# A change to a kernel

A Trainium2 kernel in raw Bass. Each change is traced through the code before it is run; then its result is given, and at the end why.

## The inputs

From the reference program:

~~~python
D_MODEL = 1024
BATCH = 1
SEQ = 512
DEPTH = 2
N_MIXERS = 2
N_A_LAYERS = (DEPTH + 1) // 2
N_B_LAYERS = DEPTH // 2
EPS = 1e-6
HG_HEADS = 6
HG_KDIM = 128
HG_VDIM = 128
HG_CHUNK = 64
HG_F = HG_HEADS * HG_KDIM
HG_V = HG_HEADS * HG_VDIM
MLA_HEADS = 6
MLA_Q_LORA = 384
MLA_KV_LORA = 256
MLA_NOPE = 128
MLA_ROPE = 64
MLA_QK = MLA_NOPE + MLA_ROPE
MLA_VDIM = 128
ROPE_THETA = 10000.0
Q_BLOCK = 128
MEM_LEN = 256
MEM_HEADS = 4
MEM_HDIM = 64
MEM_W = MEM_HEADS * MEM_HDIM
MIX_W = 768
OUT_W = MIX_W + MEM_W
HG_IN_W = 2 * HG_F + 2 * HG_V + MEM_W
MLA_IN_W = MLA_Q_LORA + MLA_KV_LORA + MLA_ROPE + MEM_W
D_FF = 2816
CONV_W = 3
DEPTH_2 = 1
CTX_LEN = 256
GRID_W = 64
W_CONV = 512
W_FNO = 512
N_FGROUPS = 4
N_HEADS = 8
HEAD_DIM = 64
W_ATTN = N_HEADS * HEAD_DIM
WIN_H = 8
WIN_W = 16
Q_BLOCK_W = 16
K_BLOCK_W = 2 * WIN_W
N_BRANCH = 3
NEG_INF = -1e30
D_IN = 4 * W_CONV + 2 * W_FNO + 4 * W_ATTN + N_BRANCH * D_MODEL
KV_LO = 4 * W_CONV + 2 * W_FNO + W_ATTN
def setup_inputs(seed=0):
    out = dict(first_inputs(seed))
    for name, value in second_inputs(seed + 1).items():
        if name != "x":
            out[name + "_2"] = value
    return out
def setup_inputs(seed=0):
    import zlib
    import numpy as np
    out = dict(_drawn_inputs(seed))
    spreads = {}
    factors = {'mix_norm_g': 3.416,
     'ffn_norm_g': 2.847,
     'mem_norm_g': 8.0,
     'mem_q_norm_g': 8.0,
     'mem_k_norm_g': 8.0,
     'conv_b': 2.941,
     'hg_lb_logits': 2.729,
     'hg_out_norm_g': 4.768,
     'mla_qa_norm_g': 8.0,
     'mla_kva_norm_g': 8.0,
     'mla_q_norm_g': 8.0,
     'mla_k_norm_g': 8.0,
     'ctx_2': 8.0,
     'c_ctx_2': 3.944,
     'norm_g_2': 5.454,
     'b_ada_2': 8.0,
     'b_in_2': 8.0,
     'b_conv_2': 64.0,
     'rpb_2': 200.0,
     'w_br_c_2': 2.769}
    for name, (base, spread) in spreads.items():
        noise = np.random.default_rng([zlib.crc32(name.encode()), seed]).standard_normal(out[name].shape)
        drawn = base * np.exp(spread * noise) if base else spread * noise
        out[name] = __import__('jax').numpy.asarray(drawn.astype(out[name].dtype))
    for name, factor in factors.items():
        out[name] = (out[name] * factor).astype(out[name].dtype)
    return out
~~~

## The kernel

This version passes the check below. Parts that the changes do not touch are left out, as marked.

~~~python
from contextlib import ExitStack
import numpy as np
import concourse.bass as bass
from concourse import mybir
from concourse.alu_op_type import AluOpType as ALU
F32, F32R, U32, I32 = mybir.dt.float32, mybir.dt.float32r, mybir.dt.uint32, mybir.dt.int32
ACT = mybir.ActivationFunctionType
AX = mybir.AxisListType.X
P, T, D, KC = 128, 512, 1024, 8
NMEM = 256
FF = 2816
FC = FF // P
HH = 6
# ... lines 14 to 17 left out
KCS = [0, 8, 24, 32]
S_Z0 = 0
S_M = S_Z0 + 6
S_Z0B = S_M + 4
S_O0 = S_Z0B + 7
# ... lines 23 to 25 left out
S_UQ = S_Z1 + 4
S_O1 = S_UQ + 6
# ... lines 28 to 35 left out
S_F = S_BA + 2
# ... lines 37 to 65 left out
        self.eng, self.sem, self.n = eng, sem, 0
# ... lines 67 to 70 left out
def build(nc, dr, out):
# ... lines 72 to 74 left out
    def at(name, off, shape, dt=F32):
# ... lines 76 to 92 left out
    tb = [scr[:, 2, :], scr[:, 3, :]]
    rstd4 = scr[:, 0, :]
    def w(name, kb, shape, dt=F32):
        return at(name, WORK + int(kb * KB), shape, dt)
# ... lines 97 to 102 left out
    memT = w("memT", 60, [P, KC, NMEM])
    msq = w("msq", 68, [P, 3, NMEM])
    mtok = w("mtok", 76, [P, 2, D])
    sqx, rstd2 = w("sqx", 76, [P, T]), w("rstd2", 78, [P, T])
    hq, hk, hb, hgate = (w(n, k, [P, HH, T]) for n, k in (("hq", 0), ("hk", 12), ("hb", 24), ("hgate", 36)))
    hv = w("hv", 48, [P, 4, HH * P])
    hA = w("hA", 60, [P, HH, T])
    qm0 = w("qm0", 72, [P, 2, T])
    km0 = w("km0", 84, [P, 2, NMEM])
    vm0 = w("vm0", 86, [P, 2, NMEM])
    hkT = hk[:].rearrange("p h (c k) -> p h c k", k=P)
    hS = w("hS", 24, [P, 3, HH, P])
# ... lines 115 to 121 stand in the diff
    lh, ll = w("lh", 52, [P, 5, T], F32R), w("ll", 62, [P, 5, T], F32R)
    cosT, sinT = w("cosT", 72, [P, T]), w("sinT", 74, [P, T])
    mv = at("mv", HR, [P, 4, HH * P])
    prm = [at("prm0", HR + 12 * KB, [P, 2, T]), w("prm1", 12, [P, 2, T])]
# ... lines 126 to 130 left out
    oh1, ol1 = w("oh1", 16, [P, HH, T], F32R), w("ol1", 34, [P, HH, T], F32R)
# ... lines 132 to 162 left out
    ps = nc.alloc_psum_tensor("ps", [P, 8, T], F32)
    def cc(name, a=0, n=None):
        return con[:, COFF[name] + a:COFF[name] + a + (n or dict(CON)[name])]
    def vv(name, j=0, n=1):
        return vec[:, VOFF[name] + j:VOFF[name] + j + n]
    nmx, sm, rc = small[:, 0:4], small[:, 4:8], small[:, 8:12]
# ... lines 169 to 176 left out
    with ExitStack() as ctx:
        def sem(name):
            return ctx.enter_context(nc.semaphore(name))
        raw_ready = [sem("raw_ready0"), sem("raw_ready1")]
        hi_ready, lo_ready = sem("hi_ready"), sem("lo_ready")
        used = sem("used")
        emptied = sem("emptied")
        x_in = [sem(f"x_in{i}") for i in range(4)]
        v_in, c_in, k_in, m_in = (sem(n) for n in ("v_in", "c_in", "k_in", "m_in"))
        tr, ev = sem("tr"), sem("ev")
        sq_ready, sq_added, sum_ready, rstd_ready = sem("sq_ready"), sem("sq_added"), sem("sum_ready"), sem("rstd_ready")
        msq_ready, msq_added = sem("msq_ready"), sem("msq_added")
        nx_hi, nx_lo, f_sc = sem("nx_hi"), sem("nx_lo"), sem("f_sc")
        t_ready, thi_ready, split_done = sem("t_ready"), sem("thi_ready"), sem("split_done")
        yn_ready, hn_sq, hn_mm, hn_rstd, hn_done = (sem(n) for n in ("yn_ready", "hn_sq", "hn_mm", "hn_rstd", "hn_done"))
        ch_act, ch_dve = sem("ch_act"), sem("ch_dve")
# ... lines 193 to 205 stand in the diff
        pos_in, rp_d, rp_a, rot_mm, rot_rd = (sem(n) for n in ("pos_in", "rp_d", "rp_a", "rot_mm", "rot_rd"))
        nl_hi, nl_lo, krs, tok_mm, v_ev = (sem(n) for n in ("nl_hi", "nl_lo", "krs", "tok_mm", "v_ev"))
        tok_ready = sem("tok_ready")
        m_mm, m_ev, m_sq, m_rs, m_gain, m_rp = (sem(n) for n in ("m_mm", "m_ev", "m_sq", "m_rs", "m_gain", "m_rp"))
        g_sc, g_mx, g_ex, g_pn, g_tp, g_pt, g_pv = (sem(n) for n in ("g_sc", "g_mx", "g_ex", "g_pn", "g_tp", "g_pt", "g_pv"))
        q_act = sem("q_act")
        ctx_in, b_in, dft_in = sem("ctx_in"), sem("b_in"), sem("dft_in")
        vt_c, vt_tr, vt_ev = sem("vt_c"), sem("vt_tr"), sem("vt_ev")
        df_mm, df_ev, df_w = sem("df_mm"), sem("df_ev"), sem("df_w")
        half_used, half_taken = sem("half_used"), sem("half_taken")
# ... lines 216 to 233 stand in the diff
        def spread(x, h):
            return x.to_broadcast([P, 3 * T // (2 * h), h])
        def rst(r):
            return rstd if r % 2 == 0 else rstd2[:]
        def sqbuf(i):
            return sqacc if i % 2 == 0 else sqx[:]
# ... lines 240 to 246 left out
        def place(pr, k):
            return FLAT.index((pr, k))
        def taken(pr, k):
            return sum(j not in (5, 6, 8) for _, j in FLAT[:place(pr, k) + 1])
        def finished(pr, k):
# ... lines 252 to 260 stand in the diff
        def _(sp):
            def load_x(q):
                sp.dma_start(xtok[:, :, 256 * q:256 * q + 256],
                             dr["x"].rearrange("a (t p) d -> p (a t) d", p=P)[:, :, 256 * q:256 * q + 256]).then_inc(x_in[q], 16)
            def load(s, src):
                if s >= 2:
                    sp.wait_ge(lo_ready, s - 1)
                wd = src.shape[1]
                sp.dma_start(wraw[:, s % 2, 0:wd], src).then_inc(raw_ready[s % 2], 16)
            def load_many(s0, n, dram):
# ... lines 271 to 275 left out
                with sp.Fori(0, (n - i0) // 2) as i:
                    for u in range(2):
                        s = s0 + i0 + u
                        src = dram[bass.ds(2 * i + (i0 + u), 1), :, :].rearrange("a p n -> (a p) n")
                        sp.wait_ge(lo_ready, 2 * i + (s - 1))
                        sp.dma_start(wraw[:, s % 2, 0:wd], src).then_inc(raw_ready[s % 2], 16)
# ... lines 282 to 287 left out
            with sp.Fori(0, (S_O0 - 3) // 2) as i:
                for u in range(2):
                    src = dr["w0"][bass.ds(2 * i + (2 + u), 1), :, :].rearrange("a p n -> (a p) n")
# ... lines 291 to 307 left out
        def _(pe):
            mm = nc.tensor.matmul
            def three(o, wsl, asl, K, moving_w=False):
                for k in range(K):
                    for n, (a, b) in enumerate(((0, 0), (0, 1), (1, 0))):
                        l, r = (wsl(a, k), asl(b, k)) if not moving_w else (asl(b, k), wsl(a, k))
                        last = mm(o, l, r, start=(k == 0 and n == 0), stop=(k == K - 1 and n == 2))
                return last
            def wv(par, cols, width=256, off=0, n=P):
                return lambda a, k: (whi, wlo)[a][:, par, k * cols + off:k * cols + off + n]
            def hv_(k0=0):
                return lambda a, k: (hh, hl)[a][:, k0 + k, :]
            def first_slot(S, q, ready=split_done, act=None, order=range(8)):
                x = act or hv_()
                pe.wait_ge(lo_ready, S + 1)
                for j, k in enumerate(order):
                    pe.wait_ge(ready, q + j + 1)
                    for b in range(2):
                        o, w_ = ps[:, 2 * (S % 2) + b, :], wv(S % 2, 256, off=b * P)
# ... lines 327 to 369 left out
            def plain(par, act=None, K=8):
                a = act or hv_()
                for b in range(2):
                    last = three(ps[:, 2 * par + b, :], wv(par, 256, off=b * P), a, K)
                return last
# ... lines 375 to 390 left out
                    last = nc.tensor.transpose(ps[:, 4 + n % 2, tt * P:(tt + 1) * P], xtok[:, tt, n * P:(n + 1) * P], cc("ident"))
                last.then_inc(tr, 1)
            def norm_sum(n):
# ... lines 394 to 396 left out
                mm(ps[:, 7, :], cc("ones"), tb[1], start=False, stop=True).then_inc(sum_ready, 1)
            def out_slots(S, q, early=False, act=None, order=range(8)):
                x = act or hv_()
                def body(par):
                    return plain(par, x)
                pe.wait_ge(emptied, S - 1 if early else S)
                first_slot(S, q, act=x, order=order)
                slot_loop(S + 1, 2, body, early=early)
                s = S + 3
                pe.wait_ge(emptied, s - 1)
                pe.wait_ge(lo_ready, s + 1)
# ... lines 408 to 413 stand in the diff
                pe.wait_ge(lo_ready, s + 1)
                plain(s % 2).then_inc(used, 1)
            first_slot(S_Z0, 0, nx_lo)
            norm_sum(0)
            pe.wait_ge(m_in, 16)
            for n in range(4):
                pe.wait_ge(ev, 8 + n - 1)
                for j in range(4):
                    k, mt = 2 * n + j // 2, j % 2
                    last = nc.tensor.transpose(ps[:, 4 + n % 2, j * P:(j + 1) * P], mtok[:, mt, k * P:(k + 1) * P], cc("ident"))
# ... lines 424 to 429 left out
            mm(ps[:, 4, 0:NMEM], cc("ones"), msq[:, 2, :], start=True, stop=True).then_inc(sum_ready, 1)
# ... lines 431 to 443 left out
                nc.tensor.transpose(ps[:, 5, 48 + tt:49 + tt], rstdn[0:1, tt * P:(tt + 1) * P], cc("ident")[0:1, 0:1])
# ... lines 445 to 449 left out
                def act(a, k):
                    return (mh, ml)[a][l][:, k, :]
# ... lines 452 to 468 left out
            def hn_sums(r, mats):
                if r >= 2:
                    pe.wait_ge(hn_rstd, r - 1)
                for j, m in enumerate(mats):
                    i = HN_AT[r] + j
                    pe.wait_ge(hn_sq, i + 1)
                    lhs, rhs = m(i)
                    mm(ps[:, 4 + r % 2, :], lhs, rhs, start=(j == 0), stop=(j == len(mats) - 1)).then_inc(hn_mm, 1)
            def whole(name):
                return lambda i: (cc(name), sqbuf(i))
# ... lines 479 to 487 left out
            pe.wait_ge(emptied, S_Z0B + 3)
            for k in range(8):
                for hf in range(2):
# ... lines 491 to 495 left out
                    for h in range(3 * hf, 3 * hf + 3):
                        for c in range(4):
# ... lines 498 to 501 left out
                            elif k < 7:
                                mm(ps[0:64, h, t], hk[:, h, t], hq[:, h, t], start=True, stop=True)
                                last = mm(ps[64:128, h, u], hk[:, h, u], hq[:, h, u], start=True, stop=True)
                            else:
                                last = mm(ps[0:64, h, u], hk[:, h, t], hq[:, h, u], start=True, stop=True)
                    last.then_inc(lv_mm, 1)
                s, b = S_Z0B + 3 + k // 2, k % 2
                if b == 0:
                    pe.wait_ge(emptied, s)
                    pe.wait_ge(lo_ready, s + 1)
                last = three(ps[:, 6 + b, :], wv(s % 2, 256, off=b * P), hv_(), 8)
# ... lines 513 to 587 stand in the diff
                with pe.Fori(0, 4) as i:
                    for n in range(2):
                        s = S_D + 2 * n
                        pe.wait_ge(emptied, 4 * i + (s - 2))
                        for hf in range(2):
                            pe.wait_ge(lo_ready, 4 * i + (s + hf + 1))
# ... lines 594 to 601 left out
                            last.then_inc(used, 1)
# ... lines 603 to 605 left out
            pe.wait_ge(lo_ready, S_Z1 + 2)
            plain((S_Z1 + 1) % 2).then_inc(used, 1)
# ... lines 608 to 610 left out
            pe.wait_ge(lo_ready, S_Z1 + 3)
            plain(S_Z1 % 2).then_inc(used, 1)
# ... lines 613 to 620 left out
            def job(pr, k):
# ... lines 622 to 646 left out
                elif k < 7:
                    for a_ in range(2):
                        tt = 2 * (k - 5) + a_
# ... lines 650 to 667 left out
                        last = nc.tensor.transpose(ps[:, bank, x * P:(x + 1) * P], rstd4[:, x * P:(x + 1) * P], cc("ident"))
# ... lines 669 to 674 left out
            def step_scores(n):
                if n < 8:
                    hp, t = n // 4, slice(n % 4 * P, n % 4 * P + P)
# ... lines 678 to 691 left out
            def step_pv(n):
                if n < 8:
                    hp, t = n // 4, slice(n % 4 * P, n % 4 * P + P)
# ... lines 695 to 701 left out
                if i == 0:
                    pe.wait_ge(t_ready, Q_Y1 + 2 * pr + 2)
# ... lines 704 to 710 left out
            hn_sums(H_C1 + 1, [whole("ones")] * 2)
            pe.wait_ge(m_gain, 1)
            mm(ps[:, 6, :], cc("rot"), z1[:, 7, :], start=True, stop=True).then_inc(rot_mm, 1)
            pe.wait_ge(emptied, S_Z1 + 4)
            pe.wait_ge(hn_done, H_QM1 + 2)
            step_scores(0).then_inc(g_sc, 1)
            pe.wait_ge(hn_rstd, H_C1 + 2)
# ... lines 718 to 736 stand in the diff
                        job(pr, k)
                if n:
                    for e in range(2):
# ... lines 740 to 742 left out
                        for c in range(chunks(n - 1)):
                            last = nc.tensor.transpose(ps[:, 4 + e, c * P:(c + 1) * P], prm[(n - 1) % 2][:, e, c * P:(c + 1) * P], cc("ident"))
                        last.then_inc(g_tp, 1)
                if n >= 17:
# ... lines 747 to 753 stand in the diff
                        pe.wait_ge(m_ev, taken(n // 4 - 1, 11))
                        pe.wait_ge(m_rp, 2 * (n // 4) + 2)
                    step_scores(n + 1).then_inc(g_sc, 1)
                if n:
# ... lines 758 to 775 stand in the diff
                if n >= 2:
                    pe.wait_ge(ev, 12 + n - 1)
                for j in range(4):
                    k, mt = 2 * n + j // 2, j % 2
                    last = nc.tensor.transpose(ps[:, 4 + n % 2, j * P:(j + 1) * P], ctok[:, mt, k * P:(k + 1) * P], cc("ident"))
# ... lines 781 to 784 left out
            slot_loop(S_QKV, 2, plain, q=Q_H2)
            ctx_tr(2)
            ctx_tr(3)
            pe.wait_ge(lo_ready, S_QKV + 3)
            pe.wait_ge(emptied, S_QKV + 1)
            plain(S_QKV % 2).then_inc(used, 1)
            pe.wait_ge(msq_added, 16)
            mm(ps[:, 6, 0:NMEM], cc("ones"), csq[:, 2, :], start=True, stop=True).then_inc(sum_ready, 1)
            def kv_ctx(par):
                pe.wait_ge(split_done, Q_CTX + 8)
# ... lines 795 to 803 left out
            for u in range(2):
# ... lines 805 to 809 left out
                for j in (2 * u, 2 * u + 1):
                    pe.wait_ge(vt_c, j + 1)
                    for q in range(3):
# ... lines 813 to 815 left out
                        for i in range(4 if q < 2 else 2):
                            src = vtmp[:, j % 2, (4 * q + i) * P:(4 * q + i + 1) * P] if q < 2 else wvc[:, j, i * P:(i + 1) * P]
                            last = nc.tensor.transpose(ps[:, 6 + n % 2, i * P:(i + 1) * P], src, cc("ident"))
                        last.then_inc(vt_tr, 1)
            def win_scores(p):
                cb, hp = p // 4, p % 4
# ... lines 822 to 831 left out
            def win_pv(p):
                cb, hp = p // 4, p % 4
# ... lines 834 to 853 left out
                            last = nc.tensor.transpose(ps[:, 6 + e, c * P:(c + 1) * P], pr2[:, e, c * P:(c + 1) * P], cc("ident"))
# ... lines 855 to 920 left out
                    last = nc.tensor.transpose(ps[:, k % 2, tt * P:(tt + 1) * P], yT[:, k, tt * P:(tt + 1) * P], cc("ident"))
                last.then_inc(y_tr, 1)
        @block.gpsimd
        def _(pool):
# ... lines 925 to 990 left out
            def bias(p):
                cb, hp = p // 4, p % 4
                off = (0, -8, -8, -16)[cb] + 16
# ... lines 994 to 1010 left out
        def _(act):
# ... lines 1012 to 1030 left out
            def conv_upto(n):
                while state["conv"] <= min(n, NS - 1):
                    conv(state["conv"])
                    state["conv"] += 1
            def hi(dst, src=None, wd=T):
                q = state["q"]
                act.wait_ge(t_ready, q + 1)
                A(dst, (src if src is not None else tb[q % 2])[:, 0:wd], ACT.Copy).then_inc(thi_ready, 1)
                state["q"] += 1
# ... lines 1040 to 1093 left out
            def hn_sq_(r, tiles):
                for j, (wait, x) in enumerate(tiles):
                    i = HN_AT[r] + j
                    if wait:
                        wait()
                    if i >= 2:
                        act.wait_ge(hn_mm, i - 1)
                    A(sqbuf(i), x, ACT.Square).then_inc(hn_sq, 1)
            def hn_ln(r, scale, eps):
                act.wait_ge(hn_mm, HN_AT[r + 1])
                if r >= 2:
                    act.wait_ge(hn_done, r - 1)
                link(A(rst(r), ps[:, 4 + r % 2, :], ACT.Ln, bias=eps, scale=scale))
                A(rst(r), rst(r), ACT.Exp, scale=-0.5).then_inc(hn_rstd, 1)
            def hn_pipe(items):
                for n in range(len(items) + 1):
                    if n < len(items):
                        items[n][1]()
                    if n:
                        r, _, scale, eps, then = items[n - 1]
                        hn_ln(r, scale, eps)
                        if then:
                            then()
            for l in range(2):
                conv_upto(S_M + 2 * l + 2)
                hn_sq_(H_KM + l, [(lambda: act.wait_ge(emptied, S_M + 2 * l + 1), (km0, km1)[l][:].rearrange("p a b -> p (a b)"))])
                conv_upto(S_M + 2 * l + 3)
            for l in range(2):
                hn_ln(H_KM + l, 1.0 / 64, cc("e1"))
            act.wait_ge(g_dve, 1)
# ... lines 1124 to 1170 stand in the diff
                for j in range(4):
                    conv_upto(S + j + 1)
                    for k in (2 * j, 2 * j + 1):
                        i = 8 * n + k
# ... lines 1175 to 1181 left out
                        A(tb[k % 2], xT[:, k, :], ACT.Square).then_inc(sq_ready, 1)
# ... lines 1183 to 1186 left out
            def ffn_up(S, layer):
# ... lines 1188 to 1191 left out
                with act.Fori(0, 11) as i:
                    for u in range(2):
# ... lines 1194 to 1197 left out
                        for ab in range(2):
# ... lines 1199 to 1201 left out
                            A(scr[:, 2 * u + ab, :], ps[:, 2 * par + ab, :], ACT.Identity, bias=vec[:, bass.ds(2 * i + col, 1)],
                              scale=vec[:, bass.ds(2 * i + wc, 1)]).then_inc(f_acc, 1)
# ... lines 1204 to 1274 left out
            def job(pr, k):
                if k in (5, 6):
# ... lines 1277 to 1281 left out
                    for a in range(2):
                        tt = 2 * (k - 5) + a
                        last = A(mv[:, tt, pr * 256:(pr + 1) * 256], ps[:, FB + place(pr, k) % 2, 256 * a:256 * a + 256], ACT.Copy,
                                 scale=rtok[:, tt:tt + 1])
# ... lines 1286 to 1444 left out
        def _(dve):
            V = nc.vector
            TT, TS, STT = V.tensor_tensor, V.tensor_scalar, V.scalar_tensor_tensor
            link = Chain(dve, ch_dve)
            state = {"q": 0, "pend": None}
            def flush():
                if state["pend"] is None:
                    return
                q, src, dh, dl = state["pend"]
                dve.wait_ge(thi_ready, q + 1)
                TT(dl, src, dh.bitcast(F32), ALU.subtract).then_inc(split_done, 1)
                state["pend"] = None
            def split(emit, dh, dl, src=None, wd=T):
                q = state["q"]
                t = (src if src is not None else tb[q % 2])[:, 0:wd]
                if q >= 2:
                    dve.wait_ge(split_done, q - 1)
                emit(t).then_inc(t_ready, 1)
                state["q"] += 1
                flush()
                state["pend"] = (q, t, dh, dl)
# ... lines 1466 to 1500 left out
            def copy(dst, src):
                return TS(dst, src, 1.0, None, ALU.mult)
            def hn_apply(r, ops):
                dve.wait_ge(hn_rstd, r + 1)
                for n, (dst, src, g) in enumerate(ops):
                    ins = STT(out=dst, in0=src, scalar=g, in1=rst(r), op0=ALU.mult, op1=ALU.mult)
                ins.then_inc(hn_done, 1)
            def take_z0(s):
# ... lines 1509 to 1515 left out
                else:
                    dst, n = (hq, 0) if j < 3 else (hk, 6) if j < 6 else (qm0, 18) if j < 10 else (hgate, 20)
# ... lines 1518 to 1586 left out
            dve.wait_ge(g_act, 3)
            for k in range(8):
                for hf in range(2):
                    dve.wait_ge(lv_mm, 2 * k + hf + 1)
                    if k == 0:
# ... lines 1592 to 1596 left out
                        STT(out=q, in0=q, scalar=SC, in1=hb[:, 3 * hf:3 * hf + 3, :], op0=ALU.mult, op1=ALU.mult).then_inc(lv_q, 1)
# ... lines 1598 to 1601 left out
                    right = pairs(hq, hf, h)[:, :, h:2 * h]
# ... lines 1603 to 1605 left out
                    src = ps[:, 3 * hf:3 * hf + 3, :].rearrange("p a t -> p (a t)").rearrange("p (c g t) -> p c g t", c=12, t=2 * h)[:, :, :, h:2 * h]
                    dst = hA[:, 3 * hf:3 * hf + 3, :].rearrange("p a t -> p (a t)").rearrange("p (c g t) -> p c g t", c=12, t=2 * h)[:, :, :, h:2 * h]
                    V.copy_predicated(dst, msk.unsqueeze(1).to_broadcast([P, 12, n, h]), src).then_inc(lv_cp, 1)
                if k % 2:
# ... lines 1610 to 1619 stand in the diff
                        ins = STT(out=hS[:, c, n, :], in0=hS[:, c - 1, n, :], scalar=chunk_decay[:, n * 4 + c:n * 4 + c + 1], in1=kvp,
                                  op0=ALU.mult, op1=ALU.add)
# ... lines 1622 to 1669 stand in the diff
                dve.wait_ge(raw_ready[s % 2], 16 * (s // 2 + 1))
                V.tensor_copy(whi[:, s % 2, :], wraw[:, s % 2, :]).then_inc(hi_ready, 1)
            sq_count = {S_O0 + 5: 16, S_D0 + 17: 24, S_O1 + 5: 32, S_D1 + 17: 40}
            def out_proj(S, n, gate=None, nx=None, g=None):
# ... lines 1674 to 1691 left out
                dve.wait_ge(half_used, n // 2 + 1)
# ... lines 1693 to 1823 left out
            V.tensor_copy(identr[:], cc("ident"))
# ... lines 1825 to 1882 left out
            B_AX, B_AB, B_AC, B_AZ, B_FU, B_FZ, B_Q, B_K, B_V, B_CZ, B_GA, B_GF, B_GC = 0, 4, 8, 12, 16, 20, 24, 28, 32, 36, 40, 48, 56
# ... lines 1884 to 2142 left out
def kernel(**inputs):
# ... lines 2144 to 2147 left out
    for name, a in layout({k: np.asarray(v) for k, v in inputs.items()}).items():
        a = np.ascontiguousarray(a)
        arrays["in_" + name] = a
        dr[name] = nc.dram_tensor("in_" + name, a.shape, mybir.dt.from_np(a.dtype), kind="ExternalInput").ap()
# ... lines 2152 to 2154 left out
~~~

## The check

Each version is built for the chip and then run in the instruction-level simulator with its race detector on. The run must end, and the outputs must be finite and agree with the reference within bounds. A version can fail by a data race, a semaphore race, a deadlock, NaN or inf, wrong values, a read of memory that it has not written, or a refusal by the build. The simulator fills memory that was never written with NaN and refuses most reads of bytes that still belong to an earlier tile.

## Change 1, to the kernel above

~~~diff
--- before.py
+++ after.py
@@ -115,7 +115,8 @@
     oh0, ol0 = w("oh0", 36, [P, KC, T], F32R), w("ol0", 60, [P, KC, T], F32R)
     gh = w("gh", 0, [P, FC, T], F32R)
     gl = w("gl", 44, [P, FC, T], F32R)
-    pr0, pt0 = w("pr0", 0, [P, 3, T]), [w("pt00", 12, [P, 4, T]), w("pt01", 24, [P, 4, T])]
+    prm0 = [w(f"prm0{i}", 80 + 2 * i, [P, 2, NMEM]) for i in range(2)]
+    ptm0 = w("ptm0", 14, [P, 2, 2, P])
     z1 = w("z1", 0, [P, 8, T])
     mqn, mqr, mkn, mkr = (w("mqn", 16, [P, HH, T]), w("mqr", 28, [P, 3, T]), w("mkn", 34, [P, HH, T]),
                           w("mkr", 46, [P, 3, T]))
@@ -193,13 +194,14 @@
         f_acc, f_tap, f_conv, f_silu, f_g, f_hi, f_lo = (sem(n) for n in ("f_acc", "f_tap", "f_conv", "f_silu", "f_g", "f_hi", "f_lo"))
         g_act, g_dve = sem("g_act"), sem("g_dve")
         lv_k, lv_q, lv_t, lv_mm, lv_cp = (sem(n) for n in ("lv_k", "lv_q", "lv_t", "lv_mm", "lv_cp"))
-        st_tr, st_tc, st_kv, st_s = (sem(n) for n in ("st_tr", "st_tc", "st_kv", "st_s"))
-        ho_mm, ho_cp = sem("ho_mm"), sem("ho_cp")
+        st_tr, st_ta, st_td, st_kv, st_s = (sem(n) for n in ("st_tr", "st_ta", "st_td", "st_kv", "st_s"))
+        ho_mm, ho_u, ho_sq, ho_sum, ho_rs = (sem(n) for n in ("ho_mm", "ho_u", "ho_sq", "ho_sum", "ho_rs"))
+        y_t, y_hi, y_lo = sem("y_t"), sem("y_hi"), sem("y_lo")
+        e_sc, e_mx, e_ex, e_pn, e_tp, e_pa, e_pd, e_pv = (
+            sem(n) for n in ("e_sc", "e_mx", "e_ex", "e_pn", "e_tp", "e_pa", "e_pd", "e_pv"))
         ada_in = [sem(f"ada_in{i}") for i in range(3)]
         cs_zero = sem("cs_zero")
         ada_used, ada_cs, ada_row, ada_t, mod_ready = (sem(n) for n in ("ada_used", "ada_cs", "ada_row", "ada_t", "mod_ready"))
-        sc_ready, mx_ready, ex_ready, pn_ready, tp_ready, pt_ready, pv_done, o_read = (
-            sem(n) for n in ("sc_ready", "mx_ready", "ex_ready", "pn_ready", "tp_ready", "pt_ready", "pv_done", "o_read"))
         bm_ready, ctx_used = sem("bm_ready"), sem("ctx_used")
         w_sc, w_mx, w_ex, w_pn, w_tp, w_pt, w_pv, w_o = (
             sem(n) for n in ("w_sc", "w_mx", "w_ex", "w_pn", "w_tp", "w_pt", "w_pv", "w_o"))
@@ -216,18 +218,16 @@
         y_tr, y_ev, out_done = sem("y_tr"), sem("y_ev"), sem("out_done")
         block = ctx.enter_context(nc.Block())
         Q_MEM = 0
-        Q_Y0 = Q_MEM + 16
-        Q_Y1 = Q_Y0 + 8
+        Q_Y1 = Q_MEM + 16
         Q_H2 = Q_Y1 + 8
         Q_CTX = Q_H2 + 8
         Q_BC = Q_CTX + 8
         Q_BA = Q_BC + 4
         Q_BF = Q_BA + 4
         Q_M2 = Q_BF + 4
-        A_M0, G_M0 = 0, 0
         W_FILL = S_QKV + 7
-        H_KM, H_HG, H_QM0, H_QM1, H_C1 = 0, 2, 8, 10, 12
-        HN_IN = [1] * 12 + [3, 2]
+        H_KM, H_QM0, H_QM1, H_C1 = 0, 2, 4, 6
+        HN_IN = [1] * 6 + [3, 2]
         HN_AT = [sum(HN_IN[:i]) for i in range(len(HN_IN) + 1)]
         def pairs(x, hf, h):
             return x[:, 3 * hf:3 * hf + 3, :].rearrange("p a t -> p (a t)").rearrange("p (g t) -> p g t", t=2 * h)
@@ -252,9 +252,6 @@
             return sum(j not in (2, 6) for _, j in FLAT[:place(pr, k) + 1])
         def chunks(n):
             return 2 if n < 8 else (n - 8) % 4 + 1
-        def units(kind):
-            if kind == "mem":
-                return [(2, h // 2, h % 2 == 1 and tt == 3) for h in range(4) for tt in range(4)]
         def fill_bank(m):
             return ps[:, m % 3, :]
         @block.sync
@@ -408,6 +405,32 @@
                 for b in range(2):
                     three(ps[:, 2 * (s % 2) + b, :], wv(s % 2, 256, off=b * P),
                           x, 8).then_inc((half_used, used)[b], 1)
+            def out_part(s, j0, j1, order, ready, q, act):
+                for j in range(j0, j1):
+                    k = order[j]
+                    pe.wait_ge(ready, q + j + 1)
+                    for b in range(2):
+                        o, w_ = ps[:, 2 * (s % 2) + b, :], wv(s % 2, 256, off=b * P)
+                        mm(o, w_(0, k), act(0, k), start=(j == 0), stop=False)
+                        mm(o, w_(0, k), act(1, k), start=False, stop=False)
+                        last = mm(o, w_(1, k), act(0, k), start=False, stop=(j == 7))
+                return last
+            def out_rest(S, order, ready, q, act):
+                pe.wait_ge(lo_ready, S + 2)
+                out_part(S + 1, 0, 2, order, ready, q, act)
+                out_part(S, 6, 8, order, ready, q, act).then_inc(used, 1)
+                out_part(S + 1, 2, 8, order, ready, q, act).then_inc(used, 1)
+                pe.wait_ge(emptied, S + 1)
+                pe.wait_ge(lo_ready, S + 3)
+                plain(S % 2, act).then_inc(used, 1)
+                pe.wait_ge(emptied, S + 2)
+                pe.wait_ge(lo_ready, S + 4)
+                s = S + 3
+                for b in range(2):
+                    three(ps[:, 2 * (s % 2) + b, :], wv(s % 2, 256, off=b * P), act, 8).then_inc((half_used, used)[b], 1)
+            Y0_ORDER = (0, 1, 2, 3, 4, 6, 5, 7)
+            def y0_act(a, k):
+                return (oh0, ol0)[a][:, k, :]
             def mid_slot(s):
                 if s > 1:
                     pe.wait_ge(emptied, s - 1)
@@ -513,75 +536,100 @@
                 if b:
                     last.then_inc(used, 1)
             pe.wait_ge(lv_cp, 16)
-            for n in range(HH):
+            for j in range(2):
+                hn_sums(H_QM0 + j, [whole("b64")])
+            def key_transposes(n):
                 pe.wait_ge(lv_k, 13 + n // 3)
                 if n >= 2:
-                    pe.wait_ge(st_tc, n - 1)
+                    pe.wait_ge((st_ta, st_td)[n % 2], n // 2)
                 for c in range(3):
                     last = nc.tensor.transpose(ps[:, n % 2, c * P:(c + 1) * P], hk[:, n, c * P:(c + 1) * P], cc("ident"))
                 last.then_inc(st_tr, 1)
-            for n in range(HH):
-                pe.wait_ge(st_tc, n + 1)
+            def key_values(n):
+                pe.wait_ge((st_ta, st_td)[n % 2], n // 2 + 1)
                 if n >= 2:
                     pe.wait_ge(st_s, n - 1)
+                else:
+                    pe.wait_ge(emptied, S_O0)
                 for c in range(3):
-                    last = mm(ps[:, 2 + n % 2, c * P:(c + 1) * P], hkT[:, n, c, :], hv[:, c, n * P:(n + 1) * P],
+                    last = mm(ps[:, 6 + n % 2, c * P:(c + 1) * P], hkT[:, n, c, :], hv[:, c, n * P:(n + 1) * P],
                               start=True, stop=True)
                 last.then_inc(st_kv, 1)
-            for h in range(HH):
-                if h == 0:
-                    pe.wait_ge(st_tc, HH)
+            def head_out(h):
                 pe.wait_ge(st_s, h + 1)
                 if h >= 2:
-                    pe.wait_ge(ho_cp, h - 1)
+                    pe.wait_ge(ho_u, h - 1)
+                    pe.wait_ge(ho_sq, h - 1)
                 for c in range(4):
                     t = slice(c * P, (c + 1) * P)
-                    last = mm(ps[:, h % 2, t], hv[:, c, h * P:(h + 1) * P], hA[:, h, t], start=True, stop=(c == 0))
+                    last = mm(ps[:, 2 + h % 2, t], hv[:, c, h * P:(h + 1) * P], hA[:, h, t], start=True, stop=(c == 0))
                     if c:
-                        last = mm(ps[:, h % 2, t], hS[:, c - 1, h, :], hq[:, h, t], start=False, stop=True)
+                        last = mm(ps[:, 2 + h % 2, t], hS[:, c - 1, h, :], hq[:, h, t], start=False, stop=True)
                 last.then_inc(ho_mm, 1)
-                if h >= 1:
-                    hn_sums(H_HG + h - 1, [whole("ones")])
-            hn_sums(H_HG + 5, [whole("ones")])
-            for j in range(2):
-                hn_sums(H_QM0 + j, [whole("b64")])
-            def attention(kind, U0, G0, scores, pv, ready=None):
-                us = units(kind)
-                for n in range(len(us) + 3):
-                    if n < len(us):
-                        u = U0 + n
-                        if n == 0 and ready:
-                            ready()
-                        if u >= 3:
-                            pe.wait_ge(ex_ready, u - 2)
-                        scores(n, 4 + u % 3).then_inc(sc_ready, 1)
-                    if 2 <= n < len(us) + 2:
-                        u = U0 + n - 2
-                        pe.wait_ge(pn_ready, u + 1)
-                        if u >= 2:
-                            pe.wait_ge(pt_ready, u - 1)
-                        b = (7, 3)[u % 2]
-                        for j in range(us[n - 2][0]):
-                            last = nc.tensor.transpose(ps[:, b, j * P:(j + 1) * P], pr0[:, u % 3, j * P:(j + 1) * P], cc("ident"))
-                        last.then_inc(tp_ready, 1)
-                    if n >= 3 and us[n - 3][2]:
-                        g = G0 + us[n - 3][1]
-                        pe.wait_ge(pt_ready, U0 + n - 2)
-                        pv(us[n - 3][1], g % 2).then_inc(pv_done, 1)
-            def mem_attention(q, kmm, vmm):
-                def scores(n, b):
-                    h, tt = n // 4, n % 4
-                    r = slice(64 * (h % 2), 64 * (h % 2) + 64)
-                    return mm(ps[:, b, 0:NMEM], q[r, h // 2, tt * P:(tt + 1) * P], kmm[r, h // 2, :], start=True, stop=True)
-                def pv(g, b):
-                    for h in (2 * g, 2 * g + 1):
-                        for c in range(2):
-                            last = mm(ps[64 * (h % 2):64 * (h % 2) + 64, b, :], vmm[:, c, h * 64:(h + 1) * 64],
-                                      pt0[h % 2][:, c, :], start=(c == 0), stop=(c == 1))
-                    return last
-                attention("mem", A_M0, G_M0, scores, pv, lambda: pe.wait_ge(hn_done, H_QM0 + 2))
-            mem_attention(qm0, km0, vm0)
-            out_slots(S_O0, Q_Y0, act=lambda a, k: (oh0, ol0)[a][:, k, :])
+            def head_sum(h):
+                pe.wait_ge(ho_sq, h + 1)
+                if h >= 2:
+                    pe.wait_ge(y_lo, Y0_ORDER.index(h - 2) + 1)
+                else:
+                    pe.wait_ge(hn_done, H_QM0 + h + 1)
+                mm(ps[:, 4 + h % 2, :], cc("ones"), sqbuf(h), start=True, stop=True).then_inc(ho_sum, 1)
+            def mem_scores(n):
+                t = slice(n % 4 * P, n % 4 * P + P)
+                for e in range(2):
+                    r = slice(64 * e, 64 * e + 64)
+                    last = mm(ps[:, e, 0:NMEM], qm0[r, n // 4, t], km0[r, n // 4, :], start=True, stop=True)
+                last.then_inc(e_sc, 1)
+            def mem_transposes(n):
+                if n == 0:
+                    pe.wait_ge(st_s, HH)
+                else:
+                    pe.wait_ge(e_pa, n)
+                    pe.wait_ge(e_pd, n)
+                for e in range(2):
+                    pe.wait_ge(e_pn, 2 * n + e + 1)
+                    for c in range(2):
+                        last = nc.tensor.transpose(ps[:, 6, (2 * e + c) * P:(2 * e + c + 1) * P], prm0[n % 2][:, e, c * P:(c + 1) * P], cc("ident"))
+                    last.then_inc(e_tp, 1)
+            def mem_values(n):
+                t = slice(n % 4 * P, n % 4 * P + P)
+                pe.wait_ge(e_pa, n + 1)
+                pe.wait_ge(e_pd, n + 1)
+                if n == 4:
+                    pe.wait_ge(y_lo, Y0_ORDER.index(6) + 1)
+                for c in range(2):
+                    for e in range(2):
+                        h = 2 * (n // 4) + e
+                        last = mm(ps[64 * e:64 * e + 64, 7, t], vm0[:, c, h * 64:(h + 1) * 64], ptm0[:, e, c, :],
+                                  start=(c == 0), stop=(c == 1))
+                last.then_inc(e_pv, 1)
+            key_transposes(0)
+            for n in range(HH):
+                if n + 1 < HH:
+                    key_transposes(n + 1)
+                key_values(n)
+            head_out(0)
+            pe.wait_ge(hn_done, H_QM0 + 2)
+            mem_scores(0)
+            for n in range(9):
+                if n < 5:
+                    head_out(n + 1)
+                if n < 6:
+                    head_sum(n)
+                else:
+                    if n == 6:
+                        pe.wait_ge(ho_u, 6)
+                        pe.wait_ge(ho_sq, 6)
+                        pe.wait_ge(lo_ready, S_O0 + 1)
+                    out_part(S_O0, 2 * n - 12, 2 * n - 10, Y0_ORDER, y_lo, 0, y0_act)
+                if n:
+                    mem_transposes(n - 1)
+                if n < 7:
+                    pe.wait_ge(e_ex, 2 * n + 2)
+                    mem_scores(n + 1)
+                if n:
+                    mem_values(n - 1)
+            pe.wait_ge(e_ex, 16)
+            out_rest(S_O0, Y0_ORDER, y_lo, 0, y0_act)
             def ffn(S_U, S_D, layer):
                 slot_loop(S_U, 22, plain, raw=(2 * layer + 1, 2 * layer + 1, S_U - 1))
                 pe.wait_ge(f_lo, 22 * layer + 11)
@@ -718,19 +766,9 @@
             for tt in range(4):
                 last = nc.tensor.transpose(ps[:, 7, tt:tt + 1], rstd2[0:1, tt * P:(tt + 1) * P], cc("ident")[0:1, 0:1])
             last.then_inc(tok_mm, 1)
-            Y_ORDER = (6, 7, 0, 1, 2, 3, 4, 5)
-            def y_act(a, k):
+            Y1_ORDER = (6, 7, 0, 1, 2, 3, 4, 5)
+            def y1_act(a, k):
                 return (oh1, ol1)[a][:, k, :] if k < 6 else (ohm, olm)[a][:, k - 6, :]
-            def out_part(s, j0, j1):
-                for j in range(j0, j1):
-                    k = Y_ORDER[j]
-                    pe.wait_ge(split_done, Q_Y1 + j + 1)
-                    for b in range(2):
-                        o, w_ = ps[:, 2 * (s % 2) + b, :], wv(s % 2, 256, off=b * P)
-                        mm(o, w_(0, k), y_act(0, k), start=(j == 0), stop=False)
-                        mm(o, w_(0, k), y_act(1, k), start=False, stop=False)
-                        last = mm(o, w_(1, k), y_act(0, k), start=False, stop=(j == 7))
-                return last
             for n in range(21):
                 if n < 20:
                     for pr, k in JOBS[n + 1]:
@@ -747,7 +785,7 @@
                     if n == 17:
                         pe.wait_ge(m_ev, taken(2, 11))
                         pe.wait_ge(lo_ready, S_O1 + 1)
-                    out_part(S_O1, *((0, 2), (2, 4), (4, 5), (5, 6))[n - 17])
+                    out_part(S_O1, *((0, 2), (2, 4), (4, 5), (5, 6))[n - 17], Y1_ORDER, split_done, Q_Y1, y1_act)
                 if n < 19:
                     pe.wait_ge(g_ex, 2 * n + 2)
                     if n >= 7 and n % 4 == 3:
@@ -758,18 +796,7 @@
                     pe.wait_ge(g_pt, 2 * n)
                     step_pv(n - 1).then_inc(g_pv, 1)
             pe.wait_ge(g_ex, 40)
-            pe.wait_ge(lo_ready, S_O1 + 2)
-            out_part(S_O1 + 1, 0, 2)
-            out_part(S_O1, 6, 8).then_inc(used, 1)
-            out_part(S_O1 + 1, 2, 8).then_inc(used, 1)
-            pe.wait_ge(emptied, S_O1 + 1)
-            pe.wait_ge(lo_ready, S_O1 + 3)
-            plain(S_O1 % 2, y_act).then_inc(used, 1)
-            pe.wait_ge(emptied, S_O1 + 2)
-            pe.wait_ge(lo_ready, S_O1 + 4)
-            for b in range(2):
-                three(ps[:, 2 * ((S_O1 + 3) % 2) + b, :], wv((S_O1 + 3) % 2, 256, off=b * P),
-                      y_act, 8).then_inc((half_used, used)[b], 1)
+            out_rest(S_O1, Y1_ORDER, split_done, Q_Y1, y1_act)
             ffn(S_U1, S_D1, 1)
             norm_sum(4)
             def ctx_tr(n):
@@ -1124,47 +1151,71 @@
             A(lbx[:, 0:18], lbx[:, 0:18], ACT.Exp).then_inc(g_act, 1)
             A(hk[:], hk[:], ACT.Sigmoid).then_inc(g_act, 1)
             A(hq[:], hq[:], ACT.Silu).then_inc(g_act, 1)
-            for s in range(S_Z0B + 2, S_O0 + 1):
+            for s in range(S_Z0B + 2, S_Z0B + 6):
                 conv_upto(s)
-            conv_upto(S_O0 + 1)
-            for n in range(HH):
+            act.wait_ge(emptied, S_Z0B + 4)
+            for j in range(2):
+                hn_sq_(H_QM0 + j, [(None, qm0[:, j, :])])
+            conv_upto(S_O0)
+            act.wait_ge(emptied, S_Z0B + 6)
+            A(hgate[:, 0:4, :], hgate[:, 0:4, :], ACT.Silu).then_inc(g_act, 1)
+            def keys_by_token(n):
                 act.wait_ge(st_tr, n + 1)
-                A(hkT[:, n, 0:3, :], ps[:, n % 2, 0:3 * P].rearrange("p (c k) -> p c k", k=P), ACT.Copy).then_inc(st_tc, 1)
+                A(hkT[:, n, 0:3, :], ps[:, n % 2, 0:3 * P].rearrange("p (c k) -> p c k", k=P), ACT.Copy).then_inc(st_ta, 1)
+            def query_root(j):
+                b = ps[:, 4 + j, :]
+                act.wait_ge(hn_mm, HN_AT[H_QM0 + j + 1])
+                link(A(b, b, ACT.Ln, bias=cc("e64"), scale=1.0))
+                A(b, b, ACT.Exp, scale=-0.5).then_inc(hn_rstd, 1)
+            def head_square(h):
+                act.wait_ge(ho_mm, h + 1)
+                if h >= 2:
+                    act.wait_ge(ho_sum, h - 1)
+                A(sqbuf(h), ps[:, 2 + h % 2, :], ACT.Square).then_inc(ho_sq, 1)
+            def head_hi(h):
+                act.wait_ge(y_t, h + 1)
+                A(oh0[:, h, :], ps[:, 4 + h % 2, :], ACT.Copy).then_inc(y_hi, 1)
+            def mem_hi(hp):
+                act.wait_ge(e_pv, 4 * hp + 4)
+                A(oh0[:, 6 + hp, :], ps[:, 7, :], ACT.Copy).then_inc(y_hi, 1)
+            keys_by_token(0)
             act.wait_ge(emptied, S_O0)
-            A(hgate[:], hgate[:], ACT.Silu).then_inc(g_act, 1)
+            A(hgate[:, 4:6, :], hgate[:, 4:6, :], ACT.Silu).then_inc(g_act, 1)
             nc.scalar.preload_act_table_set("natural_log_exp_and_others")
-            hn_pipe([(H_HG + h, lambda h=h: hn_sq_(H_HG + h, [(lambda: act.wait_ge(ho_cp, h + 1), hA[:, h, :])]), 1.0 / P, cc("e1"),
-                      (lambda h=h: hi(oh0[:, h - 1, :])) if h else None) for h in range(HH)] +
-                    [(H_QM0 + j, lambda j=j: hn_sq_(H_QM0 + j, [(None, qm0[:, j, :])]), 1.0, cc("e64"),
-                      None if j else lambda: hi(oh0[:, 5, :])) for j in range(2)])
-            def attention(kind, U0, G0, prb, evac, pvbuf, xh, chunk):
-                us = units(kind)
-                for n in range(len(us) + 4):
-                    if n < len(us):
-                        u = U0 + n
-                        wd = us[n][0] * P
-                        act.wait_ge(mx_ready, u + 1)
-                        if u >= 3:
-                            act.wait_ge(tp_ready, u - 2)
-                        A(prb[:, u % 3, 0:wd], ps[:, 4 + u % 3, 0:wd], ACT.Exp, bias=nmx[:, u % 4:u % 4 + 1],
-                          accum_out=sm[:, u % 4:u % 4 + 1]).then_inc(ex_ready, 1)
-                    if 2 <= n < len(us) + 2:
-                        m = n - 2
-                        u = U0 + m
-                        act.wait_ge(tp_ready, u + 1)
-                        w_ = pvbuf(m)
-                        if w_:
-                            act.wait_ge(pv_done, w_)
-                        dst, src = evac(m, ps[:, (7, 3)[u % 2], :])
-                        A(dst, src, ACT.Copy).then_inc(pt_ready, 1)
-                    if n >= 4 and us[n - 4][2]:
-                        hi(xh[:, chunk + us[n - 4][1], :])
-            def mem_att():
-                def evac(m, b):
-                    h, tt = m // 4, m % 4
-                    return pt0[h % 2][:, 0:2, tt * P:(tt + 1) * P], b[:, 0:256].rearrange("p (c t) -> p c t", t=P)
-                attention("mem", A_M0, G_M0, pr0, evac, lambda m: G_M0 + 1 if m >= 8 else G_M0, oh0, 6)
-            mem_att()
+            keys_by_token(2)
+            query_root(0)
+            keys_by_token(4)
+            query_root(1)
+            head_square(0)
+            for n in range(9):
+                if n < 8:
+                    act.wait_ge(e_mx, n + 1)
+                    if n >= 2:
+                        act.wait_ge(e_tp, 2 * n - 2)
+                    for e in range(2):
+                        c = 2 * (n % 2) + e
+                        A(prm0[n % 2][:, e, :], ps[:, e, 0:NMEM], ACT.Exp, bias=nmx[:, c:c + 1],
+                          accum_out=sm[:, c:c + 1]).then_inc(e_ex, 1)
+                if 1 <= n < 7:
+                    head_hi(n - 1)
+                if n == 5:
+                    mem_hi(0)
+                if n < 5:
+                    head_square(n + 1)
+                b = ps[:, 4 + n % 2, :]
+                if n < 6:
+                    act.wait_ge(ho_sum, n + 1)
+                    link(A(b, b, ACT.Ln, bias=cc("e1"), scale=1.0 / P))
+                if n:
+                    act.wait_ge(e_tp, 2 * n - 1)
+                    if n >= 2:
+                        act.wait_ge(e_pv, n - 1)
+                    A(ptm0[:, 0, :, :], ps[:, 6, 0:256].rearrange("p (c t) -> p c t", t=P), ACT.Copy).then_inc(e_pa, 1)
+                if n < 6:
+                    A(b, b, ACT.Exp, scale=-0.5).then_inc(ho_rs, 1)
+                if n == 4:
+                    conv_upto(S_O0 + 1)
+            mem_hi(1)
             def out_proj(S, n, g=None):
                 conv_upto(S + 1)
                 conv_upto(S + 2)
@@ -1610,10 +1661,13 @@
                     take_z0(S_Z0B + 3 + k // 2)
             dve.wait_ge(lv_t, 14)
             link(V.tensor_copy(chunk_decay.rearrange("p (h c) -> p h c", c=4), hb[:].rearrange("p h (c t) -> p h c t", t=P)[:, :, :, P - 1]))
-            for n in range(HH):
+            def keys_by_token(n):
+                dve.wait_ge(st_tr, n + 1)
+                V.tensor_copy(hkT[:, n, 0:3, :], ps[:, n % 2, 0:3 * P].rearrange("p (c k) -> p c k", k=P)).then_inc(st_td, 1)
+            def states(n):
                 dve.wait_ge(st_kv, n + 1)
                 for c in range(3):
-                    kvp = ps[:, 2 + n % 2, c * P:(c + 1) * P]
+                    kvp = ps[:, 6 + n % 2, c * P:(c + 1) * P]
                     if c == 0:
                         ins = copy(hS[:, 0, n, :], kvp)
                     else:
@@ -1622,48 +1676,63 @@
                     if c < 2:
                         link(ins)
                 ins.then_inc(st_s, 1)
-            dve.wait_ge(g_act, 4)
+            def query_norm(j):
+                dve.wait_ge(hn_rstd, H_QM0 + j + 1)
+                STT(out=qm0[:, j, :], in0=qm0[:, j, :], scalar=vv("mq0"), in1=ps[:, 4 + j, :], op0=ALU.mult, op1=ALU.mult).then_inc(hn_done, 1)
             def gated(h):
-                split(lambda t: TT(t, hA[:, h, :], hgate[:, h, :], ALU.mult), oh0[:, h, :], ol0[:, h, :])
-            for h in range(HH):
                 dve.wait_ge(ho_mm, h + 1)
-                V.tensor_copy(hA[:, h, :], ps[:, h % 2, :]).then_inc(ho_cp, 1)
-                if h >= 1:
-                    hn_apply(H_HG + h - 1, [(hA[:, h - 1, :], hA[:, h - 1, :], vv("hgo"))])
-                    dve.wait_ge(hn_done, H_HG + h)
-                    gated(h - 1)
-            hn_apply(H_HG + 5, [(hA[:, 5, :], hA[:, 5, :], vv("hgo"))])
-            dve.wait_ge(hn_done, H_HG + 6)
-            gated(5)
-            flush()
-            for j in range(2):
-                hn_apply(H_QM0 + j, [(qm0[:, j, :], qm0[:, j, :], vv("mq0"))])
-            def attention(kind, U0, G0, prb, consume):
-                us = units(kind)
-                for n in range(len(us) + 4):
-                    if n < len(us):
-                        u = U0 + n
-                        wd = us[n][0] * P
-                        dve.wait_ge(sc_ready, u + 1)
-                        V.tensor_reduce(nmx[:, u % 4:u % 4 + 1], ps[:, 4 + u % 3, 0:wd], AX, ALU.max,
-                                        negate=True).then_inc(mx_ready, 1)
-                    if 1 <= n < len(us) + 1:
-                        u = U0 + n - 1
-                        wd = us[n - 1][0] * P
-                        dve.wait_ge(ex_ready, u + 1)
-                        link(V.reciprocal(rc[:, u % 4:u % 4 + 1], sm[:, u % 4:u % 4 + 1]))
-                        x = prb[:, u % 3, 0:wd]
-                        TS(x, x, rc[:, u % 4:u % 4 + 1], None, ALU.mult).then_inc(pn_ready, 1)
-                    if n >= 4 and us[n - 4][2]:
-                        g = us[n - 4][1]
-                        dve.wait_ge(pv_done, G0 + g + 1)
-                        consume(g, (G0 + g) % 2)
-            def take(c, xh, xl):
-                def f(g, b):
-                    split(lambda t: copy(t, ps[:, b, :]), xh[:, c + g, :], xl[:, c + g, :])
-                return f
-            attention("mem", A_M0, G_M0, pr0, take(6, oh0, ol0))
-            flush()
+                if h in (0, 4):
+                    dve.wait_ge(g_act, 4 + h // 4)
+                if h >= 2:
+                    dve.wait_ge(y_t, h - 1)
+                TT(tb[h % 2], ps[:, 2 + h % 2, :], hgate[:, h, :], ALU.mult).then_inc(ho_u, 1)
+            def head_norm(h):
+                b = ps[:, 4 + h % 2, :]
+                dve.wait_ge(ho_rs, h + 1)
+                dve.wait_ge(ho_u, h + 1)
+                STT(out=b, in0=tb[h % 2], scalar=vv("hgo"), in1=b, op0=ALU.mult, op1=ALU.mult).then_inc(y_t, 1)
+            def low(k, bank_, n):
+                dve.wait_ge(y_hi, n + 1)
+                TT(ol0[:, k, :], ps[:, bank_, :], oh0[:, k, :].bitcast(F32), ALU.subtract).then_inc(y_lo, 1)
+            keys_by_token(1)
+            states(0)
+            keys_by_token(3)
+            states(1)
+            keys_by_token(5)
+            states(2)
+            query_norm(0)
+            states(3)
+            query_norm(1)
+            states(4)
+            states(5)
+            gated(0)
+            for n in range(9):
+                if n < 8:
+                    c = 2 * (n % 2)
+                    dve.wait_ge(e_sc, n + 1)
+                    V.tensor_reduce(nmx[:, c:c + 2], ps[:, 0:2, 0:NMEM], AX, ALU.max, negate=True).then_inc(e_mx, 1)
+                if 1 <= n < 7:
+                    head_norm(n - 1)
+                if n < 8:
+                    dve.wait_ge(e_ex, 2 * n + 2)
+                    link(V.reciprocal(rc[:, c:c + 2], sm[:, c:c + 2]))
+                    for e in range(2):
+                        x = prm0[n % 2][:, e, :]
+                        TS(x, x, rc[:, c + e:c + e + 1], None, ALU.mult).then_inc(e_pn, 1)
+                if n < 5:
+                    gated(n + 1)
+                if 1 <= n < 6:
+                    low(n - 1, 4 + (n - 1) % 2, n - 1)
+                if n == 5:
+                    low(6, 7, 5)
+                if n == 6:
+                    low(5, 5, 6)
+                if n:
+                    dve.wait_ge(e_tp, 2 * n)
+                    if n >= 2:
+                        dve.wait_ge(e_pv, n - 1)
+                    V.tensor_copy(ptm0[:, 1, :, :], ps[:, 6, 256:512].rearrange("p (c t) -> p c t", t=P)).then_inc(e_pd, 1)
+            low(7, 7, 7)
             def round_slot(s):
                 dve.wait_ge(used, s - 1)
                 dve.wait_ge(sq_ready, sq_count[s])
~~~

### Trace

1. The diff, in order.
- SBUF: `pr0`, `pt0` go; `prm0` (80 and 82 KB, 2 KB each) and `ptm0` (14 KB, 2 KB) arrive.
- Semaphores: `st_tc`, `ho_cp` and the `sc_ready` family go; `st_ta/st_td`, `ho_*`, `y_*`, `e_*` arrive.
- Constants: `Q_Y0` goes, `Q_Y1`=16; `H_HG` goes, `H_QM0`=2, `H_QM1`=4, `H_C1`=6.
- `units` goes; PE gains `out_part` and `out_rest`.
- PE middle: keys on banks 0/1, key-values on 6/7, head outputs on 2/3, sums on 4/5, memory scores on 0/1, memory transposes on 6, memory values on 7.
- Layer 1 uses the shared `out_part/out_rest`.
- ACT: `hgate` SiLU in two parts, roots in PSUM, a nine-trip loop.
- DVE: a matching nine-trip loop, with `low` writing `ol0`.

2. Do the new SBUF ranges hit live data? `ptm0` 14–16 KB is `hk` head 1, last read by `key_values(1)`. Its first write waits on `e_tp`, raised later on the in-order PE. `prm0` 80–84 lies above `rstd2` (78–80) and below `km0` (84). `ol0[k]` for k<6 is `hA[k]`. `low(0)` follows `y_hi`, `y_t` and `ho_mm`, so `head_out(0)` has finished reading. `ol0[6]` is `qm0[:,0]`, read by scores 0..3; `low(6,7,5)` follows `e_pv`≥4. `oh0[6]` at 48–50 KB is part of `hv`; `mem_hi(0)` waits `e_pv`≥4, and `head_out(5)` at PE n=4 precedes `mem_values(3)`. No range is overwritten early.

3. Slots: `S_Z0B`=10, `S_O0`=17. The `take_z0` body is partly left out; its tile numbers (`qm0` 18, `hgate` 20) fit slot 13 for `qm0` and 14..16 for `hgate`. The ACT waits 14, 16 and 17 match. `g_act` reaches 4 and 5, as `gated` asks at h=0 and h=4. Later `g_act` waits, if any, are out of view.

4. Key stage. PE issues kt0, kt1, kv0, kt2, kv1, kt3, kv2 and so on. kv0 needs `st_ta`≥1 and `emptied`≥17; kt2 needs `st_ta`≥1; kt3 needs `st_td`≥1. kv3 needs `st_td`≥2 and `st_s`≥2, and DVE gives keys(3) before states(1). kv4 needs `st_s`≥3, and DVE keys(5) needs only kt5, issued before kv4. The stage runs through.

5. Root counters. `hn_rstd` is 2 after the two keys, then 3 and 4, matching `H_QM0 + j + 1`. `HN_AT[3]`=3 and `HN_AT[4]`=4 match the sums. `hn_done` ends at 4, and `head_sum(0)` and `(1)` ask 3 and 4. `head_square(0)` reuses `sqacc` after `query_root(1)` has waited `hn_mm`≥4.

6. Could the loop deadlock? PE n=2: `head_sum(2)` needs `y_lo`≥1, from DVE n=1, which needs `y_hi`≥1 from ACT n=1, which needs `y_t`≥1 from DVE n=1 before `low`. PE n=5: `mem_values(4)` needs `y_lo`≥6. DVE n=5 does `low(4)` and `low(6,7,5)`, whose `y_hi` 5 and 6 come from ACT n=5; that needs `e_pv`≥4 from PE n=4. PE n=8 needs `y_lo`≥5 and 6, while its scores have ended. The final `low(7,7,7)` needs `y_hi`≥8, from `mem_hi(1)` after `e_pv`≥8. ACT supplies tiles in the order 0,1,2,3,4,6,5,7, equal to `Y0_ORDER`. No cycle appears.

7. Values and operands. The gate is multiplied first, but `ho_sq` squares the ungated head, so `tb * hgo * rstd` is still the normalised head times its gate. `STT` and `TT` each take one PSUM tensor input, which is legal. In `mem_values` the two heads write partitions 0–63 and 64–127, so a start flag in one leaves the other's bits alone. `mem_scores` sends its two row tiles to banks 0 and 1.

8. Small columns: `nmx`, `sm` and `rc` use `2*(n%2)+e`. Exp at n waits `e_tp`≥2n-2, so unit n-2 is transposed and its `sm` has been read. `mem_scores(n+1)` waits `e_ex`≥2n+2. These are closed.

9. Bank 6 in `mem_transposes`. PE does e=0, increments `e_tp`, then for e=1 waits only `pe.wait_ge(e_pn, 2 * n + e + 1)` and writes columns 256:512 of `ps[:, 6]`. ACT starts from `act.wait_ge(e_tp, 2 * n - 1)`. For trip n=1 that is `e_tp`≥1, the e=0 increment alone, and it then reads `ps[:, 6, 0:256]`. Does anything hold the e=1 transposes until `e_pa`? In `mem_transposes` the `e_pa` wait stands only at the top of the call, with n rather than n+1. So a PE write and an ACT read of bank 6, on all quadrants, are unordered. The columns differ, but the Trainium skill's PSUM page says a collision goes by bank and quadrant, not by address. The middle trip n=4 repeats it: `e_tp`≥7 admits ACT while the eighth increment's transposes are pending.

10. The same bank has a second pair: ACT copies columns 0:256 and DVE copies 256:512, one after `e_tp` 2n-1 and the other after 2n. Neither waits for the other.

11. Banks 2/3: `head_square(h)` on ACT waits `ho_mm`≥h+1 and `ho_sum`; `gated(h)` on DVE waits `ho_mm`≥h+1, `g_act` and `y_t`≥h-1. For h=0 nothing orders the two reads of bank 2. The PSUM page counts ScalarE read against VectorE read as a collision too. The removed code had DVE copy the bank to `hA` and ACT square from SBUF, so this pairing is new.

12. Remaining banks. On 4/5, `ho_sum`, `ho_rs`, `y_t`, `y_hi` and `y_lo` form one chain, and `head_sum(h)` waits for the low part of h-2. On bank 7, `mem_values(4)` waits for `low(6)`. Banks 2/3 pass to `out_part` after `ho_u`≥6 and `ho_sq`≥6; banks 0/1 pass after `e_ex`≥16. `conv_upto(S_O0 + 1)` at ACT n=4 supplies slot 18, which `out_rest` awaits.

13. Weighing. Counters, SBUF reuse and arithmetic hold in the printed lines. What stands is unordered same-bank access: read against read on banks 2/3 first, then a PE write against an ACT read on bank 6 at the first memory unit. The bytes are disjoint or only read, so a detector working purely by bytes would stay silent, which leaves real room for a pass. Since the check names PSUM bank conflicts, the forecast is a data race.

Verdict before the run: it fails with a data race (chance of passing: 45 in 100).

### Result

The version failed with a data race.

~~~text
PsumBankConflict: PSUM bank conflict (core 0): DVE READ(ps) and the earlier Activation READ(ps) both use PSUM bank 2, partitions 0-31, and nothing orders them: the earlier instruction is Activation instruction #100 and engine DVE is only synchronized with Activation instructions through #99.
Prior Instruction I-7439 : ACT Activation wait:S[ho_mm]>=1 out=[dt.float32@scr_59_set:[[2048, 128], [1, 512]]] in=[dt.float32@ps_set+1024:[[4096, 128], [1, 512]], 0, 1, 0] func=ActivationFunctionType.Square  update:S[ho_sq]++1
Current Instruction I-9280 : DVE TensorTensor wait:S[g_act]>=4 out=[dt.float32@scr_59_set+1024:[[2048, 128], [1, 512]]] in=[dt.float32@ps_set+1024:[[4096, 128], [1, 512]], dt.float32@hgate_78_set:[[3072, 128], [1, 512]]] op=AluOpType.mult  update:S[ho_u]++1
~~~

## Trying a fix

Steps 9, 10 and 11 found these faults. Step 11 is the reported one: ACT #100, the `Square` of bank 2 that raises `ho_sq`, against the DVE `TT` raising `ho_u`, synchronized only through #99. `gated` must wait for `ho_sq`. On bank 6, ACT must await both transposes and DVE must follow `e_pa`.

~~~diff
--- before.py
+++ after.py
@@ -1208,5 +1208,5 @@
                     link(A(b, b, ACT.Ln, bias=cc("e1"), scale=1.0 / P))
                 if n:
-                    act.wait_ge(e_tp, 2 * n - 1)
+                    act.wait_ge(e_tp, 2 * n)
                     if n >= 2:
                         act.wait_ge(e_pv, n - 1)
@@ -1686,4 +1686,5 @@
                 if h >= 2:
                     dve.wait_ge(y_t, h - 1)
+                dve.wait_ge(ho_sq, h + 1)
                 TT(tb[h % 2], ps[:, 2 + h % 2, :], hgate[:, h, :], ALU.mult).then_inc(ho_u, 1)
             def head_norm(h):
@@ -1730,4 +1731,5 @@
                 if n:
                     dve.wait_ge(e_tp, 2 * n)
+                    dve.wait_ge(e_pa, n)
                     if n >= 2:
                         dve.wait_ge(e_pv, n - 1)
~~~

Each shared bank now has one order: square then gate on 2/3; both transposes, ACT copy, DVE copy on 6. The new waits could deadlock, but ACT reaches `head_square(n + 1)` after only `e_mx` and `y_t` counts that DVE raised earlier in trip n, and `e_pa` n needs nothing DVE does later. Other printed banks and counts appear closed. What remains is a hidden fault resting on left-out lines, such as a later `g_act` count; passing is likely. Chance of passing: 84 in 100.

The patched version passed the check.

The run confirms that the patched version builds, ends and agrees with the reference under the detector; it was not run on a chip. The patch cures the fault. It gives up ACT's copy beside the second transposes and beside DVE's copy. The bank 6 waits were not tested alone. The forecast's "after only `e_mx` and `y_t` counts" is incomplete: `head_square(n + 1)` also follows PE's `ho_mm`, `ho_sum` and `e_tp`.

## Why change 1 failed

The rule that decides the case is in the Trainium skill's PSUM page: two engines on one bank and quadrant must be ordered, two reads included, whichever columns they touch. Before the change, DVE alone read the head's bank, into `hA`, and ACT squared from SBUF after `ho_cp`. A chip would be harmed when the reads overlap: the page measured ScalarE read with VectorE read raising `PSUM_COLLISION`, with mostly wrong data for the readers. This kernel was not run on a chip.

The trace in hindsight. Step 11 decided it, and step 13 ranked it first. Recounted, step 13 is false where it says that the check names PSUM bank conflicts: the printed check lists a data race among other failures and names no bank conflict. The forecast of a data race holds all the same. Step 13's doubt, that a detector working by bytes would stay silent, is settled: the checker reports two reads of one bank. The bank 6 faults of steps 9 and 10 were not reached by the failing run. The patched version orders them as well, so no run shows them reported. Step 3 rested partly on the left-out body of `take_z0`.

To carry over. When a change makes two engines access one PSUM bank and quadrant, reading or writing, check that one access is ordered after the other, by a wait or through a chain of waits. Two readers that share only the wait on the matmul are not ordered, and two reads already conflict.
